# A change to a kernel

A Trainium2 kernel in raw Bass. Each change is traced through the code before it is run; then its result is given, and at the end why.

## The inputs

From the reference program:

~~~python
D_MODEL = 1024
BATCH = 1
SEQ = 512
DEPTH = 1
N_MIXERS = 2
MEM_LEN = 256
D_FF = 2752
LN_EPS = 1e-5
ALPHA = (2 * DEPTH) ** 0.25
BETA_INIT = (8 * DEPTH) ** -0.25
GDN_HEADS = 6
GDN_DK = 128
GDN_DV = 128
GDN_W = GDN_HEADS * GDN_DV
GDN_CONV = 4
GDN_CHUNK = 64
DSA_HEADS = 12
DSA_DH = 64
DSA_W = DSA_HEADS * DSA_DH
DSA_KV_RANK = 256
IDX_HEADS = 8
IDX_DIM = 64
TOPK_MAX = 256
Q_BLOCK = 128
MEM_HEADS = 4
MEM_DH = 64
MEM_W = MEM_HEADS * MEM_DH
GDN_IN = 4 * GDN_W + 2 * GDN_HEADS + MEM_W
DSA_IN = DSA_W + DSA_KV_RANK + IDX_HEADS * IDX_DIM + IDX_DIM + IDX_HEADS + MEM_W
MIX_OUT = GDN_W + MEM_W
kernel_name = "hybrid_gdn_dsa_macaron_deepnorm"
~~~

The reference program's inputs, by name, type and shape:

~~~text
x: float32 [1, 512, 1024]
mem: float32 [1, 256, 1024]
l0_ffn1_w_in: float32 [1024, 5504]
l0_ffn1_w_out: float32 [2752, 1024]
l0_ln1_g: float32 [1024]
l0_ln1_b: float32 [1024]
l0_w_in: float32 [1024, 3340]
l0_conv_w: float32 [4, 2304]
l0_a_log: float32 [6]
l0_dt_bias: float32 [6]
l0_onorm_g: float32 [128]
l0_w_mem_kv: float32 [1024, 512]
l0_w_o: float32 [1024, 1024]
l0_ln2_g: float32 [1024]
l0_ln2_b: float32 [1024]
l0_ffn2_w_in: float32 [1024, 5504]
l0_ffn2_w_out: float32 [2752, 1024]
l0_ln3_g: float32 [1024]
l0_ln3_b: float32 [1024]
l1_ffn1_w_in: float32 [1024, 5504]
l1_ffn1_w_out: float32 [2752, 1024]
l1_ln1_g: float32 [1024]
l1_ln1_b: float32 [1024]
l1_w_in: float32 [1024, 1864]
l1_kv_norm_g: float32 [256]
l1_w_uk: float32 [12, 64, 256]
l1_w_uv: float32 [12, 256, 64]
l1_kidx_ln_g: float32 [64]
l1_kidx_ln_b: float32 [64]
l1_w_mem_kv: float32 [1024, 512]
l1_w_o: float32 [1024, 1024]
l1_ln2_g: float32 [1024]
l1_ln2_b: float32 [1024]
l1_ffn2_w_in: float32 [1024, 5504]
l1_ffn2_w_out: float32 [2752, 1024]
l1_ln3_g: float32 [1024]
l1_ln3_b: float32 [1024]
~~~

## The kernel

This version passes the check below. Parts that the changes do not touch are left out, as marked.

~~~python
from contextlib import ExitStack
import concourse.bass as bass
from concourse import mybir
P = 128
T = 512
D = 1024
F = 2752
KC = D // P
TC = T // P
FC = F // P
FR = F - FC * P
NB_IN = 2 * FC + 1
NB_OUT = FC + 1
RING = 4
ALPHA = 2.0 ** 0.25
LN_EPS = 1e-5
H = 6
G = 2
HG = H // G
TAPS = 4
LEVELS = 7
M = 256
MC = M // P
# ... lines 24 to 29 stand in the diff
ALU = mybir.AluOpType
ACT = mybir.ActivationFunctionType
# ... lines 32 to 40 stand in the diff
        def sb(name, shape, dt=F32):
            return ctx.enter_context(nc.sbuf_tensor(name, shape, dt))
        def sem(name):
            return ctx.enter_context(nc.semaphore(name))
        w_raw = sb("w_raw", [P, RING, D])
        w_hi = sb("w_hi", [P, RING, D], F32R)
        w_lo = sb("w_lo", [P, RING, D], F32R)
        xT_hi = sb("xT_hi", [P, KC, T], F32R)
        xT_lo = sb("xT_lo", [P, KC, T], F32R)
# ... lines 50 to 52 left out
        ident = sb("ident", [P, P])
# ... lines 54 to 62 left out
        shift = sb("shift", [P, TC])
        wba = sb("wba", [P, KC, NBA])
        wba_hi = sb("wba_hi", [P, KC, NBA], F32R)
        wba_lo = sb("wba_lo", [P, KC, NBA], F32R)
        conv_rows = sb("conv_rows", [TAPS * 3 * H, P])
        conv_w = sb("conv_w", [P, TAPS, 3 * H])
        onorm = sb("onorm", [P, 1])
# ... lines 70 to 76 stand in the diff
            return nc.alloc_sbuf_tensor_at(name, shape, dt, offset=zoff + offset)
        z = placed("z", 0, [P, TC, D])
        memT_hi = placed("memT_hi", 0, [P, KC, M], F32R)
        memT_lo = placed("memT_lo", 8192, [P, KC, M], F32R)
        HREG = 16384
        h = placed("h", HREG, [P, FC + 1, T])
        h_hi = placed("h_hi", HREG + 45056, [P, RING, T], F32R)
        h_lo = placed("h_lo", HREG + 53248, [P, RING, T], F32R)
        silu_g = placed("silu_g", HREG + 61440, [P, 2, T])
        chan = placed("chan", HREG, [P, NC, T])
        qm = placed("qm", HREG + 49152, [P, 2, T])
# ... lines 88 to 97 stand in the diff
        decay = group_buffers("decay", 0)
        amat = group_buffers("amat", 2 * UB)
        qk = group_buffers("qk", 4 * UB)
# ... lines 101 to 103 left out
        invT = group_buffers("invT", HREG + 57344)
# ... lines 105 to 111 left out
        ps = ctx.enter_context(nc.psum_tensor("ps", [P, 8, T], F32))
# ... lines 113 to 115 left out
        block_done = sem("block_done")
# ... lines 117 to 128 left out
        small_loaded = sem("small_loaded")
# ... lines 130 to 134 left out
        xT_hi_ready = sem("xT_hi_ready")
        xT_lo_ready = sem("xT_lo_ready")
        const_ready = sem("const_ready")
# ... lines 138 to 145 stand in the diff
        conv_step = sem("conv_step")
        conv_done = sem("conv_done")
        chan_ready = sem("chan_ready")
        gate_ready = sem("gate_ready")
# ... lines 150 to 156 stand in the diff
        probT_ready = sem("probT_ready")
        pv_done = sem("pv_done")
        cat_hi_ready = sem("cat_hi_ready")
        cat_lo_ready = sem("cat_lo_ready")
        col_vec = sem("col_vec")
# ... lines 162 to 164 left out
        gcol_ready = sem("gcol_ready")
# ... lines 166 to 196 left out
        def by_k(n, width=P):
            return w_raw[:, n % RING, :].rearrange("p (k c) -> p k c", k=KC)[:, :, 0:width]
# ... lines 199 to 202 left out
        def by_tokens(m):
            return ps[:, 2 * m:2 * m + 2, :].rearrange("p b (k t) -> p (b k) t", t=P)
        def col(j):
            return cols[:, j, :]
        def col_ht(j):
            return cols[:, j, :].rearrange("p (h t) -> p h t", h=H)
# ... lines 209 to 227 left out
        def _(sp):
            def load(n, dst, src, i=0):
                if n >= RING:
                    sp.wait_ge(hi_ready, n - RING + 1 + RING * i)
                    sp.wait_ge(lo_ready, n - RING + 1 + RING * i)
                sp.dma_start(dst, src).then_inc(raw_loaded[n % RING], 16)
            def load_x(m):
                sp.dma_start(z[:, m, :], a["x"][0, m * P:(m + 1) * P, :]).then_inc(x_loaded[m], 16)
            def ffn_loads(base, w_in, w_out):
# ... lines 237 to 261 left out
                with sp.Fori(0, FC // RING) as i:
                    for j in range(RING):
                        load(n + j, w_raw[:, (n + j) % RING, :], out_rows[:, bass.ds(i * RING + j, 1), :], i)
                for f in range(FC // RING * RING, FC):
                    load(n + f, w_raw[:, (n + f) % RING, :], out_rows[:, f, :])
# ... lines 267 to 280 stand in the diff
            ffn_loads(FFN2, a["l0_ffn2_w_in"], a["l0_ffn2_w_out"])
            for m in range(TC):
                sp.wait_ge(xtok_ready, 2 * TC + m + 1)
                sp.dma_start(out[0, m * P:(m + 1) * P, :], z[:, m, :]).then_inc(out_stored, 16)
            sp.wait_ge(out_stored, 16 * TC)
        @block.gpsimd
        def _(pool):
            made = [0]
            def step(ins):
                made[0] += 1
                ins.then_inc(const_ready, 1)
                pool.wait_ge(const_ready, made[0])
# ... lines 293 to 299 left out
            pool.dma_start(wba[:, :, :], a["l0_w_in"].rearrange("(k p) c -> p k c", p=P)[:, :, NC * P:NC * P + NBA])\
                .then_inc(small_loaded, 16)
            pool.dma_start(conv_rows[:, :], a["l0_conv_w"].rearrange("j (c p) -> (j c) p", p=P)).then_inc(small_loaded, 16)
            pool.dma_start(onorm[:, :], a["l0_onorm_g"].rearrange("(p o) -> p o", o=1)).then_inc(small_loaded, 16)
            pool.dma_start(a_log[:, :], a["l0_a_log"].partition_broadcast(P)).then_inc(small_loaded, 16)
            pool.dma_start(dt_bias[:, :], a["l0_dt_bias"].partition_broadcast(P)).then_inc(small_loaded, 16)
# ... lines 306 to 326 left out
            def scale_residual(L):
                for m in range(TC):
# ... lines 329 to 332 left out
                    pool.tensor_scalar(ax[:, m, :], z[:, m, :], ALPHA, 1.0, ALU.mult, ALU.mult).then_inc(ax_ready, 1)
            def add_bias(L):
                for m in range(TC):
                    pool.wait_ge(gained, TC * (L - 1) + m + 1)
                    pool.tensor_tensor(z[:, m, :], z[:, m, :], ln_b[:, :], ALU.add).then_inc(xtok_ready, 1)
            def load_gb(L, g, b):
                pool.wait_ge(xtok_ready, TC * L)
                pool.dma_start(ln_g[:, :], g.partition_broadcast(P)).then_inc(gb_loaded, 16)
                pool.dma_start(ln_b[:, :], b.partition_broadcast(P)).then_inc(gb_loaded, 16)
            scale_residual(0)
# ... lines 343 to 358 stand in the diff
                for g in range(G):
                    pool.wait_ge(decay_ready, nth(t, g))
                    pool.tensor_tensor(amat[g][:, :, :], decay[g][:, :, :], mask3(below[:, :]), ALU.mult)
                    if t:
                        pool.wait_ge(o_done, nth(t - 1, g))
                    pool.tensor_tensor(qk[g][:, :, :], decay[g][:, :, :], mask3(tri[:, :]), ALU.mult).then_inc(masks_ready, 1)
                    pool.wait_ge(egrow_ready, nth(t, g))
                    pool.tensor_tensor(qdec[g][:, :, :], qdec[g][:, :, :], group_tiles(NQ, g, t), ALU.mult).then_inc(qdec_ready, 1)
                for lev in range(LEVELS):
                    for g in range(G):
# ... lines 369 to 376 left out
                        pool.tensor_tensor(part[g][lev % 2][:, :, :], amat[g][:, :, :], mask3(level[:, lev, :]),
                                           ALU.mult).then_inc(part_ready, 1)
# ... lines 379 to 382 left out
        def _(act):
            def w_split_hi(n, i=0, rows=P):
                act.wait_ge(raw_loaded[n % RING], raw_count(n) + 16 * i)
                if n >= RING:
                    act.wait_ge(block_done, n - RING + 1 + RING * i)
                act.activation(w_hi[0:rows, n % RING, :], w_raw[0:rows, n % RING, :], ACT.Copy).then_inc(hi_ready, 1)
# ... lines 389 to 456 left out
            act.wait_ge(const_ready, 3)
            boundary(0, FFN1)
            act.wait_ge(small_loaded, 16 * 5)
            act.activation(wba_hi[:, :, :], wba[:, :, :], ACT.Copy).then_inc(ba_split, 1)
            ffn(FFN1, 0)
            boundary(1, MIX)
            def mem_hi(c):
                act.wait_ge(mem_psum, c + 1)
# ... lines 465 to 533 stand in the diff
                    act.wait_ge(grow_done, nth(t, g))
                    if t:
                        act.wait_ge(o_done, nth(t - 1, g))
                    for j in range(HG):
                        ins = act.activation(decay[g][:, j, :], bank3(g, 0)[:, j, :], ACT.Abs, bias=unit(NEGG, g * HG + j, t))
                    ins.then_inc(dist_ready, 1)
                    act.activation(qdec[g][:, :, :], bank3(g, 0), ACT.Exp).then_inc(egrow_ready, 1)
                    act.wait_ge(dist_ready, nth(t, g))
                    act.activation(decay[g][:, :, :], decay[g][:, :, :], ACT.Exp, scale=-1.0).then_inc(decay_ready, 1)
                for g in range(G):
                    act.wait_ge(kq_done, nth(t, g))
                    act.wait_ge(masks_ready, nth(t, g))
                    for j in range(HG):
                        ins = act.activation(decay[g][:, j, :], bank3(g, 3)[:, j, :], ACT.Copy, scale=unit(EDEC, g * HG + j, t))
                    ins.then_inc(kdec_ready, 1)
                    act.wait_ge(vT_done, nth(t, g))
                    for j in range(HG):
                        ins = act.activation(rhs[g][:, j, :], bank3(g, 0)[:, j, :], ACT.Copy, scale=unit(BR, g * HG + j, t))
                    ins.then_inc(vb_ready, 1)
                for lev in range(1, LEVELS):
                    for g in range(G):
                        act.wait_ge(quart_done, nth_level(t, g, lev, 1))
                        act.activation(quart[g][:, :, :], bank3(g, 1), ACT.Copy).then_inc(quart_ready, 1)
                for g in range(G):
                    act.wait_ge(u_done, nth(t, g))
                    act.activation(quart[g][:, :, :], bank3(g, 1), ACT.Copy).then_inc(u_ready, 1)
                for g in range(G):
# ... lines 561 to 566 stand in the diff
            column(col(RO), col(RO), ACT.Sqrt, 5)
            for hh in range(H):
                act.wait_ge(oT_ready, hh + 1)
                act.activation(xT_hi[:, hh, :], chan[:, NG + hh, :], ACT.Copy).then_inc(cat_hi_ready, 1)
            for k in range(RING, KC):
                w_split_hi(WO + k)
# ... lines 573 to 576 left out
        def _(dve):
            steps = [0]
            def then_next(ins):
                steps[0] += 1
                ins.then_inc(dve_step, 1)
                dve.wait_ge(dve_step, steps[0])
            def w_split_lo(n, i=0, rows=P):
                dve.wait_ge(hi_ready, n + 1 + RING * i)
                dve.tensor_tensor(w_lo[0:rows, n % RING, :], w_raw[0:rows, n % RING, :],
                                  w_hi[0:rows, n % RING, :].bitcast(F32), ALU.subtract).then_inc(lo_ready, 1)
            def transposed_lo(L, m):
                dve.wait_ge(xT_hi_ready, TC * L + m + 1)
                dve.tensor_tensor(xT_lo[:, :, m * P:(m + 1) * P], by_tokens(m),
                                  xT_hi[:, :, m * P:(m + 1) * P].bitcast(F32), ALU.subtract).then_inc(xT_lo_ready, 1)
            def ffn(base, hb):
                def gated(f, i=0, rows=P):
                    dve.wait_ge(silu_ready, hb + f + 1 + 2 * i)
                    if rows == P:
                        dve.wait_ge(block_done, base + 2 * f + 2 + RING * i)
# ... lines 596 to 630 left out
            def boundary(L, n0, factor=1.0):
# ... lines 632 to 646 left out
                def gain(m):
                    dve.wait_ge(normed, TC * (L - 1) + m + 1)
                    ins = dve.tensor_tensor(z[:, m, :], z[:, m, :], ln_g[:, :], ALU.mult)
# ... lines 650 to 678 left out
                w_split_lo(n0 + 2)
                w_split_lo(n0 + 3)
                transposed_lo(L, 3)
            boundary(0, FFN1)
            dve.wait_ge(ba_split, 1)
# ... lines 684 to 779 stand in the diff
                    dve.wait_ge(masks_ready, nth(t, g))
                    for j in range(HG):
                        ins = dve.scalar_tensor_tensor(amat[g][:, j, :], bank3(g, 1)[:, j, :], unit(BR2, g * HG + j, t),
                                                       amat[g][:, j, :], ALU.mult, ALU.mult)
                    ins.then_inc(a_ready, 1)
                    dve.tensor_tensor(qk[g][:, :, :], bank3(g, 2), qk[g][:, :, :], ALU.mult).then_inc(qk_ready, 1)
# ... lines 786 to 793 left out
                for lev in range(1, LEVELS):
                    for g in range(G):
                        dve.wait_ge(double_done, nth_level(t, g, lev, 1))
                        ins = dve.tensor_tensor(invT[g][:, :, :], invT[g][:, :, :], bank3(g, 2), ALU.subtract)
                        if lev < LEVELS - 1:
                            ins = dve.tensor_tensor(inv[g][:, :, :], inv[g][:, :, :], bank3(g, 3), ALU.subtract)
                        ins.then_inc(inv_ready, 1)
                if t:
                    for g in range(G):
                        dve.wait_ge(ks_done, nth(t - 1, g))
                        dve.wait_ge(vb_ready, nth(t, g))
                        for j in range(HG):
                            ins = dve.scalar_tensor_tensor(rhs[g][:, j, :], bank3(g, 0)[:, j, :], unit(NBG, g * HG + j, t),
                                                           rhs[g][:, j, :], ALU.mult, ALU.add)
                        ins.then_inc(rhs_ready, 1)
                if t < TC - 1:
                    for g in range(G):
                        dve.wait_ge(supd_done, nth(t, g))
                        dve.wait_ge(o_done, nth(t, g))
                        if t == 0:
                            ins = dve.tensor_copy(state[:, g * HG:(g + 1) * HG, :], bank3(g, 2))
                        else:
                            for j in range(HG):
                                ins = dve.scalar_tensor_tensor(state[:, g * HG + j, :], state[:, g * HG + j, :], unit(EGL, g * HG + j, t),
                                                               bank3(g, 2)[:, j, :], ALU.mult, ALU.add)
                        ins.then_inc(state_ready, 1)
            dve.wait_ge(o_ready, nth(TC - 1, G - 1))
            dve.scalar_tensor_tensor(col(RO), col(SS), 1.0 / P, col(EPSQ), ALU.mult, ALU.add).then_inc(col_vec, 1)
            dve.wait_ge(col_act, 9)
            then_next(dve.reciprocal(col(RO), col(RO)))
            for hh in range(H):
                for t in range(TC):
                    ins = dve.tensor_scalar(tile(NV + hh, t), tile(NV + hh, t), unit(RO, hh, t), None, ALU.mult)
                ins.then_inc(on_ready, 1)
            dve.wait_ge(gate_ready, H)
# ... lines 829 to 835 stand in the diff
                w_split_lo(WO + k)
            boundary(2, FFN2, 1.0)
            ffn(FFN2, FC + 1)
            boundary(3, None, 0.5)
        @block.tensor
        def _(pe):
# ... lines 842 to 845 left out
            def split_mms(dst, w, x, first=True, last=True):
                pe.matmul(dst, w[0], x[0], start=first, stop=False)
                pe.matmul(dst, w[0], x[1], start=False, stop=False)
                return pe.matmul(dst, w[1], x[0], start=False, stop=last)
# ... lines 850 to 852 left out
            def project(n, bank, i=0, part=None):
                block_ready(n, i)
                s = n % RING
                ts = slice(0, T) if part is None else slice(part * T // 2, (part + 1) * T // 2)
                for k in range(KC):
                    ks = slice(k * P, (k + 1) * P)
                    mm = split_mms(ps[:, bank, ts], (w_hi[:, s, ks], w_lo[:, s, ks]), (xT_hi[:, k, ts], xT_lo[:, k, ts]),
                                   k == 0, k == KC - 1)
                if part != 0:
                    mm.then_inc(block_done, 1)
# ... lines 863 to 907 left out
            def ffn(base, hb):
# ... lines 909 to 925 left out
                def out_block(f, i=0):
# ... lines 927 to 932 left out
                    mm.then_inc(block_done, 1)
# ... lines 934 to 947 left out
                    finish(nb + f0, m, blocks, lambda b: acts(f0 + b, P if f0 + b < FC else FR), FR)
                return fin
            pe.wait_ge(const_ready, 2)
# ... lines 951 to 965 stand in the diff
                else:
                    pe.wait_ge(memT_lo_ready, c)
                for k in range(KC):
                    mm = pe.transpose(by_tokens(3)[:, k, :], mem_tok[:, c, k * P:(k + 1) * P], ident[:, :])
                mm.then_inc(mem_psum, 1)
# ... lines 971 to 1004 stand in the diff
                                       (memT_hi[:, k, :], memT_lo[:, k, :]), k == 0, k == KC - 1)
                else:
                    for c in range(MC):
                        for k in range(KC):
                            ks, cs = slice(k * P, (k + 1) * P), slice(c * P, (c + 1) * P)
# ... lines 1010 to 1054 stand in the diff
                        pe.wait_ge(vb_ready, nth(0, g))
                    if t > 1:
                        pe.wait_ge(rhs_ready, nth(t - 2, g))
                    for j in range(HG):
                        mm = pe.matmul(bank3(g, 0)[:, j, :], unit(DEC, g * HG + j, t).to_broadcast([P, P]), tri[:, :],
                                       start=True, stop=True)
                    mm.then_inc(grow_done, 1)
                for g in range(G):
# ... lines 1063 to 1066 left out
                    for j in range(HG):
                        hh = g * HG + j
# ... lines 1069 to 1096 left out
                if t:
                    for g in range(G):
                        pe.wait_ge(vb_ready, nth(t, g))
                        for j in range(HG):
                            hh = g * HG + j
# ... lines 1102 to 1112 left out
                for g in range(G):
# ... lines 1114 to 1119 left out
                    for j in range(HG):
                        hh = g * HG + j
                        if t:
                            pe.matmul(bank3(g, 3)[:, j, :], qdec[g][:, j, :], state[:, hh, :], start=True, stop=False)
                        mm = pe.matmul(bank3(g, 3)[:, j, :], qk[g][:, j, :], quart[g][:, j, :], start=(t == 0), stop=True)
                    mm.then_inc(o_done, 1)
            pe.wait_ge(o_ready, nth(TC - 1, G - 1))
            for hh in range(H):
                pe.wait_ge(on_ready, hh + 1)
# ... lines 1129 to 1135 stand in the diff
                block_ready(WO + k)
                for m in range(TC):
                    mm = out_mms(WO + k, m, heads(k), k == 0, False)
                mm.then_inc(block_done, 1)
            boundary(2, lambda m, blocks: finish(WO + RING, m, blocks, lambda b: heads(RING + b)), FFN2)
# ... lines 1141 to 1159 left out
~~~

## The check

Each version is built for the chip and then run in the instruction-level simulator with its race detector on. The run must end, and the outputs must be finite and agree with the reference within bounds. A version can fail by a data race, a semaphore race, a deadlock, NaN or inf, wrong values, a read of memory that it has not written, or a refusal by the build. The simulator fills memory that was never written with NaN and refuses most reads of bytes that still belong to an earlier tile.

## Change 1, to the kernel above

~~~diff
--- before.py
+++ after.py
@@ -24,6 +24,7 @@
 MDH = 64
 NQ, NK, NV, NG = 0, H, 2 * H, 3 * H
 NC = 4 * H
+HP = 2
 NBA = 2 * H
 F32 = mybir.dt.float32
 F32R = mybir.dt.float32r
@@ -32,9 +33,11 @@
 AX = mybir.AxisListType
 FFN1 = 0
 MIX = FFN1 + NB_IN + NB_OUT
-QM = MIX + NC
-KV = QM + 2
-WO = KV + 4
+GATE = MIX
+QM = GATE + H
+KV = QM + HP
+QKV = KV + 2 * HP
+WO = QKV + 3 * H
 FFN2 = WO + KC
 def build(nc, a, out):
     with ExitStack() as ctx:
@@ -70,7 +73,9 @@
         a_log = sb("a_log", [P, H])
         dt_bias = sb("dt_bias", [P, H])
         cols = sb("cols", [P, 29, H * TC])
-        small = sb("small", [P, 8, 2])
+        neg_max = sb("neg_max", [P, 2, 2 * HP])
+        prob_sum = sb("prob_sum", [P, 2 * HP])
+        qm_now = sb("qm_now", [P, HP, P])
         zoff = (nc.sbuf_base + 31) // 32 * 32
         sb("fence", [P, 16384 + 65536 + 9216 + 32], mybir.dt.uint8)
         def placed(name, offset, shape, dt=F32):
@@ -88,10 +93,11 @@
         km = placed("km", HREG + 53248, [P, 2, M])
         vm = placed("vm", HREG + 55296, [P, MC, M])
         sq = placed("sq", HREG + 57344, [P, 2, T])
-        prob = placed("prob", HREG + 61440, [P, 2, 2, M])
+        prob = placed("prob", HREG + 61440, [P, 2 * HP, M])
+        ba_rows = placed("ba_rows", HREG + 61440, [NBA, T])
         EXT = HREG + 65536
         mem_tok = placed("mem_tok", EXT, [P, MC, D])
-        probT = placed("probT", EXT, [P, 2, 2 * MC, P])
+        probT = placed("probT", EXT, [P, 2 * HP * MC, P])
         UB = HG * P * 4
         def group_buffers(name, offset):
             return [placed(f"{name}{g}", offset + g * UB, [P, HG, P]) for g in range(G)]
@@ -138,8 +144,11 @@
         out_stored = sem("out_stored")
         ba_split = sem("ba_split")
         conv_psum = sem("conv_psum")
-        conv_w_ready = sem("conv_w_ready")
         ba_done = sem("ba_done")
+        ba_copied = sem("ba_copied")
+        baT_done = sem("baT_done")
+        qm_copied = sem("qm_copied")
+        mem_o_ready = sem("mem_o_ready")
         mem_psum = sem("mem_psum")
         memT_hi_ready = sem("memT_hi_ready")
         memT_lo_ready = sem("memT_lo_ready")
@@ -150,7 +159,9 @@
         sq_ready = sem("sq_ready")
         ssq_done = sem("ssq_done")
         scores_done = sem("scores_done")
+        max_ready = sem("max_ready")
         negmax_ready = sem("negmax_ready")
+        recip_ready = sem("recip_ready")
         exp_ready = sem("exp_ready")
         prob_ready = sem("prob_ready")
         probT_done = sem("probT_done")
@@ -267,14 +278,18 @@
                 load(n + FC, w_raw[0:FR, (n + FC) % RING, :], w_out[FC * P:F, :])
             ffn_loads(FFN1, a["l0_ffn1_w_in"], a["l0_ffn1_w_out"])
             mix_cols = a["l0_w_in"].rearrange("(k p) c -> p k c", p=P)
-            with sp.Fori(0, NC // RING) as i:
-                for j in range(RING):
-                    load(MIX + j, by_k(MIX + j), mix_cols[:, :, bass.ds((i * RING + j) * P, P)], i)
-            for j in range(2):
+            for c in range(H):
+                load(GATE + c, by_k(GATE + c), mix_cols[:, :, (NG + c) * P:(NG + c + 1) * P])
+            for j in range(HP):
                 load(QM + j, by_k(QM + j), mix_cols[:, :, NC * P + NBA + j * P:NC * P + NBA + (j + 1) * P])
             kv_cols = a["l0_w_mem_kv"].rearrange("(k p) c -> p k c", p=P)
-            for j in range(4):
+            for j in range(2 * HP):
                 load(KV + j, by_k(KV + j), kv_cols[:, :, j * P:(j + 1) * P])
+            with sp.Fori(0, 3 * H // RING) as i:
+                for j in range(RING):
+                    load(QKV + j, by_k(QKV + j), mix_cols[:, :, bass.ds((i * RING + j) * P, P)], i)
+            for c in range(3 * H // RING * RING, 3 * H):
+                load(QKV + c, by_k(QKV + c), mix_cols[:, :, c * P:(c + 1) * P])
             o_rows = a["l0_w_o"].rearrange("(k p) d -> p k d", p=P)
             for k in range(KC):
                 load(WO + k, w_raw[:, (WO + k) % RING, :], o_rows[:, k, :])
@@ -343,16 +358,25 @@
             add_bias(1)
             scale_residual(1)
             load_gb(1, a["l0_ln2_g"], a["l0_ln2_b"])
+            pool.wait_ge(small_loaded, 16 * 5)
+            for hh in range(H):
+                pool.wait_ge(chan_ready, hh + 1)
+                pool.tensor_scalar(chan[:, NG + hh, :], chan[:, NG + hh, :], onorm[:, 0:1], 1.0,
+                                   ALU.mult, ALU.mult).then_inc(gate_ready, 1)
+            def queries(t):
+                if t:
+                    pool.wait_ge(scores_done, t)
+                else:
+                    pool.wait_ge(chan_ready, H + HP)
+                pool.tensor_copy(qm_now[:, :, :], qm[:, :, t * P:(t + 1) * P]).then_inc(qm_copied, 1)
+            queries(0)
             for c in range(2 * H):
-                pool.wait_ge(chan_ready, c + 1)
+                if c % RING == 2:
+                    queries(c // RING + 1)
+                pool.wait_ge(chan_ready, QKV - MIX + c + 1)
                 if c >= 2:
                     pool.wait_ge(ssq_done, c - 1)
                 pool.tensor_tensor(sq[:, c % 2, :], chan[:, c, :], chan[:, c, :], ALU.mult).then_inc(sq_ready, 1)
-            pool.wait_ge(small_loaded, 16 * 5)
-            for hh in range(H):
-                pool.wait_ge(chan_ready, NG + hh + 1)
-                pool.tensor_scalar(chan[:, NG + hh, :], chan[:, NG + hh, :], onorm[:, 0:1], 1.0,
-                                   ALU.mult, ALU.mult).then_inc(gate_ready, 1)
             def mask3(m):
                 return m.unsqueeze(1).to_broadcast([P, HG, P])
             for t in range(TC):
@@ -465,69 +489,72 @@
                 if c == 0:
                     act.wait_ge(ax_ready, 2 * TC)
                 act.activation(memT_hi[:, :, c * P:(c + 1) * P], by_tokens(3), ACT.Copy).then_inc(memT_hi_ready, 1)
+            def gate(c):
+                act.wait_ge(block_done, GATE + c + 1)
+                act.activation(chan[:, NG + c, :], ps[:, c if c < RING else c % 2, :], ACT.Silu).then_inc(chan_ready, 1)
+                w_split_hi(GATE + c + RING)
             def channel(c, i=0):
-                if c < NG:
-                    act.wait_ge(conv_done, c + 1 + RING * i)
-                    dst = chan[:, c, :] if isinstance(i, int) else chan[:, bass.ds(c + RING * i, 1), :]
-                    act.activation(dst, dst, ACT.Silu).then_inc(chan_ready, 1)
-                elif c < NC:
-                    act.wait_ge(block_done, MIX + c + 1 + RING * i)
-                    act.activation(chan[:, c, :], ps[:, c % 4, :], ACT.Silu).then_inc(chan_ready, 1)
-                elif c < NC + 2:
-                    act.wait_ge(block_done, MIX + c + 1)
-                    act.activation(qm[:, c - NC, :], ps[:, c % 4, :], ACT.Copy).then_inc(chan_ready, 1)
-                w_split_hi(MIX + c + 4, i)
-            channel(0)
-            mem_hi(0)
-            channel(1)
-            channel(2)
-            channel(3)
-            mem_hi(1)
-            with act.Fori(0, 3) as i:
-                for j in range(RING):
-                    channel(RING + j, i)
-            for c in range(4 * RING, NC + 2):
-                channel(c)
-            for j in range(4):
-                act.wait_ge(block_done, KV + j + 1)
-                if j < 2:
-                    act.activation(km[:, j, :], ps[:, (NC + 2 + j) % 4, 0:M], ACT.Copy).then_inc(chan_ready, 1)
-                else:
-                    act.activation(vm[:, :, (j - 2) * P:(j - 1) * P], ps[:, (NC + 2 + j) % 4, 0:M].rearrange("p (c n) -> p c n", c=MC),
-                                   ACT.Copy).then_inc(chan_ready, 1)
-                w_split_hi(WO + j)
+                w_split_hi(QKV + c + RING, i)
+                act.wait_ge(conv_done, c + 1 + RING * i)
+                dst = chan[:, c, :] if isinstance(i, int) else chan[:, bass.ds(c + RING * i, 1), :]
+                act.activation(dst, dst, ACT.Silu).then_inc(chan_ready, 1)
             def column(dst, src, func, need, scale=1.0):
                 act.wait_ge(col_vec, need)
                 act.activation(dst, src, func, scale=scale).then_inc(col_act, 1)
-            column(col(EA), col(AA), ACT.Exp, 1)
-            column(col(EB), col(BC), ACT.Exp, 1, -1.0)
-            column(a_log[:, :], a_log[:, :], ACT.Exp, 1)
-            column(col(LNU), col(U1), ACT.Ln, 2)
+            for c in range(3):
+                gate(c)
+            mem_hi(0)
+            for c in range(3, H):
+                gate(c)
+            mem_hi(1)
+            for j in range(HP):
+                act.wait_ge(block_done, QM + j + 1)
+                act.activation(qm[:, j, :], ps[:, j % 2, :], ACT.Copy).then_inc(chan_ready, 1)
+                w_split_hi(QM + j + RING)
+                if j == 0:
+                    column(col(EA), col(AA), ACT.Exp, 1)
+                    column(col(EB), col(BC), ACT.Exp, 1, -1.0)
+                    column(a_log[:, :], a_log[:, :], ACT.Exp, 1)
+            for j in range(2 * HP):
+                act.wait_ge(block_done, KV + j + 1)
+                if j < HP:
+                    act.activation(km[:, j, :], ps[:, j % 2, 0:M], ACT.Copy).then_inc(chan_ready, 1)
+                else:
+                    act.activation(vm[:, :, (j - HP) * P:(j - HP + 1) * P], ps[:, j % 2, 0:M].rearrange("p (c n) -> p c n", c=MC),
+                                   ACT.Copy).then_inc(chan_ready, 1)
+                w_split_hi(KV + j + RING)
+                if j == 0:
+                    column(col(LNU), col(U1), ACT.Ln, 2)
             act.wait_ge(gcol_ready, 1)
             column(col(EG), col(GCUM), ACT.Exp, 2)
             column(col(EGL), col(GL), ACT.Exp, 2)
             column(col(EDEC), col(DGL), ACT.Exp, 2)
+            def attend(c, i=0):
+                act.wait_ge(negmax_ready, i + 1)
+                for e in range(2):
+                    for hp in range(HP):
+                        u = e * HP + hp
+                        ins = act.activation(prob[:, u, :], ps[:, 4 + e, hp * M:(hp + 1) * M], ACT.Exp,
+                                             bias=neg_max[:, 1, u:u + 1], scale=MDH ** -0.5, accum_out=prob_sum[:, u:u + 1])
+                ins.then_inc(exp_ready, 1)
+                k = i if c == 2 else 0
+                channel(c, k)
+                channel(c + 1, k)
+                act.wait_ge(probT_done, i + 1)
+                act.activation(probT[:, :, :], by_tokens(3), ACT.Copy).then_inc(probT_ready, 1)
+                channel(c + 2, k)
+                act.wait_ge(pv_done, i + 1)
+                act.activation(qm[:, :, bass.ds(i * P, P)], ps[:, 3, 0:HP * P].rearrange("p (h n) -> p h n", h=HP), ACT.Copy)\
+                    .then_inc(mem_o_ready, 1)
+                channel(c + 3, k)
+            channel(0)
+            channel(1)
+            with act.Fori(0, TC - 1) as i:
+                attend(2, i)
+            attend(3 * H - RING, TC - 1)
             column(col(RR), col(R2), ACT.Sqrt, 3)
-            def exps(s):
-                act.wait_ge(negmax_ready, s + 1)
-                if s >= 2:
-                    act.wait_ge(probT_done, s - 1)
-                for e in range(2):
-                    ins = act.activation(prob[:, s % 2, e, :], ps[:, 4 + 2 * (s % 2) + e, 0:M], ACT.Exp,
-                                         bias=small[:, 2 + s % 2, e:e + 1], scale=MDH ** -0.5,
-                                         accum_out=small[:, 4 + s % 2, e:e + 1])
-                ins.then_inc(exp_ready, 1)
-            exps(0)
-            for s in range(2 * TC):
-                if s + 1 < 2 * TC:
-                    exps(s + 1)
-                t, hp = divmod(s, 2)
-                act.wait_ge(probT_done, s + 1)
-                if s >= 2:
-                    act.wait_ge(pv_done, s - 1)
-                act.activation(probT[:, s % 2, :, :].rearrange("p c n -> p (c n)"), ps[:, 0, :], ACT.Copy).then_inc(probT_ready, 1)
-                act.wait_ge(pv_done, s + 1)
-                act.activation(xT_hi[:, H + hp, t * P:(t + 1) * P], ps[:, 1, 0:P], ACT.Copy).then_inc(cat_hi_ready, 1)
+            act.wait_ge(mem_o_ready, TC)
+            act.activation(xT_hi[:, H:KC, :], qm[:, :, :], ACT.Copy).then_inc(cat_hi_ready, 1)
             act.wait_ge(col_vec, 4)
             for t in range(TC):
                 for g in range(G):
@@ -561,6 +588,8 @@
                     act.wait_ge(o_done, nth(t, g))
                     if t:
                         act.wait_ge(o_ready, nth(t - 1, g))
+                    else:
+                        act.wait_ge(cat_lo_ready, 1)
                     for j in range(HG):
                         act.activation(squares[:, g * HG + j, :], bank3(g, 3)[:, j, :], ACT.Square, accum_out=unit(SS, g * HG + j, t))
                     act.activation(group_tiles(NV, g, t), bank3(g, 3), ACT.Copy).then_inc(o_ready, 1)
@@ -684,96 +713,99 @@
             dve.tensor_tensor(wba_lo[:, :, :], wba[:, :, :], wba_hi[:, :, :].bitcast(F32), ALU.subtract).then_inc(ba_split, 1)
             ffn(FFN1, 0)
             boundary(1, MIX, 0.5)
-            dve.wait_ge(conv_psum, 1)
-            then_next(dve.tensor_copy(conv_w[:, :, :].rearrange("p j c -> p (j c)"), ps[:, 5, 0:TAPS * 3 * H]))
-            dve.wait_ge(ba_done, 1)
-            ba = ps[:, 4, 0:TC * NBA].rearrange("p (t w h) -> p w h t", t=TC, w=2)
-            dve.tensor_copy(col_ht(BC), ba[:, 0])
-            then_next(dve.tensor_tensor(col_ht(GA), ba[:, 1], dt_bias[:, :].unsqueeze(2).to_broadcast([P, H, TC]), ALU.add))
-            dve.scalar_tensor_tensor(col(AA), col(GA), -1.0, col(GA), ALU.mult, ALU.min).then_inc(col_vec, 1)
             def mem_lo(c):
                 dve.wait_ge(memT_hi_ready, c + 1)
                 dve.tensor_tensor(memT_lo[:, :, c * P:(c + 1) * P], by_tokens(3),
                                   memT_hi[:, :, c * P:(c + 1) * P].bitcast(F32), ALU.subtract).then_inc(memT_lo_ready, 1)
             def conv(c, i=0):
-                if c >= NG:
-                    w_split_lo(MIX + c + 4, i)
-                    return
-                dve.wait_ge(block_done, MIX + c + 1 + RING * i)
+                dve.wait_ge(block_done, QKV + c + 1 + RING * i)
                 at = c if isinstance(i, int) else bass.ds(c + RING * i, 1)
                 def y(s):
                     return chan[:, at, s:T]
                 def tap(j):
                     return conv_w[:, j, c:c + 1] if isinstance(i, int) else conv_w[:, j, bass.ds(c + RING * i, 1)]
                 for s in range(TAPS):
-                    src = ps[:, c % 4, 0:T - s]
+                    src = ps[:, c % 2, 0:T - s]
                     if s == 0:
                         ins = dve.tensor_scalar(y(0), src, tap(TAPS - 1), None, ALU.mult)
                     else:
                         dve.wait_ge(conv_step, (TAPS - 1) * (c + (0 if isinstance(i, int) else RING * i)) + s)
                         ins = dve.scalar_tensor_tensor(y(s), src, tap(TAPS - 1 - s), y(s), ALU.mult, ALU.add)
                     ins.then_inc(conv_step if s < TAPS - 1 else conv_done, 1)
-                w_split_lo(MIX + c + 4, i)
-            conv(0)
+                w_split_lo(QKV + c + RING, i)
+            for c in range(3):
+                w_split_lo(GATE + c + RING)
             mem_lo(0)
-            conv(1)
-            conv(2)
-            conv(3)
+            w_split_lo(GATE + 3 + RING)
+            dve.wait_ge(conv_psum, 1)
+            dve.tensor_copy(conv_w[:, :, :].rearrange("p j c -> p (j c)"), ps[:, 5, 0:TAPS * 3 * H])
+            dve.wait_ge(ba_done, 1)
+            dve.tensor_copy(ba_rows[:, :], ps[0:NBA, 4, :]).then_inc(ba_copied, 1)
+            w_split_lo(GATE + 4 + RING)
+            w_split_lo(GATE + 5 + RING)
             mem_lo(1)
-            with dve.Fori(0, 3) as i:
-                for j in range(RING):
-                    conv(RING + j, i)
-            for c in range(4 * RING, NC + 2):
-                conv(c)
-            for j in range(RING):
-                w_split_lo(WO + j)
+            dve.wait_ge(baT_done, 1)
+            ba = ps[:, 5, P:P + TC * NBA].rearrange("p (t w h) -> p w h t", t=TC, w=2)
+            dve.tensor_copy(col_ht(BC), ba[:, 0])
+            then_next(dve.tensor_tensor(col_ht(GA), ba[:, 1], dt_bias[:, :].unsqueeze(2).to_broadcast([P, H, TC]), ALU.add))
+            dve.scalar_tensor_tensor(col(AA), col(GA), -1.0, col(GA), ALU.mult, ALU.min).then_inc(col_vec, 1)
+            w_split_lo(QM + RING)
+            w_split_lo(QM + 1 + RING)
             dve.wait_ge(col_act, 3)
             dve.tensor_scalar(col(U1), col(EA), 1.0, None, ALU.add).then_inc(col_vec, 1)
             then_next(dve.tensor_scalar(col(EB1), col(EB), 1.0, None, ALU.add))
             then_next(dve.reciprocal(col(BETA), col(EB1)))
+            dve.wait_ge(col_vec, 2)
             then_next(dve.scalar_tensor_tensor(col(CORR), col(U1), 1.0, col(EA), ALU.subtract, ALU.subtract))
             then_next(dve.reciprocal(col(RU), col(U1)))
             then_next(dve.tensor_tensor(col(CORR), col(CORR), col(RU), ALU.mult))
+            w_split_lo(KV + RING)
+            w_split_lo(KV + 1 + RING)
             dve.wait_ge(col_act, 4)
             then_next(dve.tensor_tensor(col(SP), col(LNU), col(CORR), ALU.subtract))
             then_next(dve.scalar_tensor_tensor(col(SP), col(GA), 0.0, col(SP), ALU.max, ALU.add))
             dve.scalar_tensor_tensor(col_ht(DEC), col_ht(SP), -1.0, a_log[:, :].unsqueeze(2).to_broadcast([P, H, TC]),
                                      ALU.mult, ALU.mult).then_inc(g_ready, 1)
+            w_split_lo(KV + 2 + RING)
             dve.wait_ge(gcum_done, 1)
             dve.tensor_copy(col(GCUM), ps[:, 4, 64:64 + H * TC])
             then_next(dve.tensor_copy(col(GL), ps[:, 4, 96:96 + H * TC]))
             dve.tensor_scalar(col(NEGG), col(GCUM), -1.0, None, ALU.mult)
             dve.tensor_tensor(col(DGL), col(GL), col(GCUM), ALU.subtract).then_inc(gcol_ready, 1)
-            dve.wait_ge(ssq_done, 2 * H)
-            ssq = ps[:, 5, 128:128 + 2 * H * TC]
-            then_next(dve.tensor_scalar(col(KK), ssq[:, H * TC:2 * H * TC], 1e-6, None, ALU.add))
-            dve.reciprocal(col(R2), col(KK)).then_inc(col_vec, 1)
-            then_next(dve.tensor_scalar(col(EPSQ), ssq[:, 0:H * TC], 1e-6, LN_EPS * P, ALU.add, ALU.mult))
+            w_split_lo(KV + 3 + RING)
+            def attend(c, i=0):
+                k = i if c == 2 else 0
+                dve.wait_ge(scores_done, i + 1)
+                dve.tensor_reduce(neg_max[:, 0, :], ps[:, 4:6, :].rearrange("p e (h m) -> p (e h) m", h=HP), AX.X, ALU.max)\
+                    .then_inc(max_ready, 1)
+                dve.wait_ge(max_ready, i + 1)
+                dve.tensor_scalar(neg_max[:, 1, :], neg_max[:, 0, :], -(MDH ** -0.5), None, ALU.mult).then_inc(negmax_ready, 1)
+                conv(c, k)
+                dve.wait_ge(exp_ready, i + 1)
+                dve.reciprocal(prob_sum[:, :], prob_sum[:, :]).then_inc(recip_ready, 1)
+                dve.wait_ge(recip_ready, i + 1)
+                dve.tensor_tensor(prob[:, :, :], prob[:, :, :], prob_sum[:, :].unsqueeze(2).to_broadcast([P, 2 * HP, M]),
+                                  ALU.mult).then_inc(prob_ready, 1)
+                for j in range(1, RING):
+                    conv(c + j, k)
+                    if c > 2 and j == 1:
+                        dve.wait_ge(ssq_done, 2 * H)
+                        then_next(dve.tensor_scalar(col(KK), ssq[:, H * TC:2 * H * TC], 1e-6, None, ALU.add))
+                        dve.reciprocal(col(R2), col(KK)).then_inc(col_vec, 1)
+                        then_next(dve.tensor_scalar(col(EPSQ), ssq[:, 0:H * TC], 1e-6, LN_EPS * P, ALU.add, ALU.mult))
+            ssq = ps[:, 2, 0:2 * H * TC]
+            conv(0)
+            conv(1)
+            with dve.Fori(0, TC - 1) as i:
+                attend(2, i)
+            attend(3 * H - RING, TC - 1)
             dve.wait_ge(col_act, 8)
             dve.tensor_tensor(col(BR), col(BETA), col(RR), ALU.mult)
+            dve.wait_ge(col_vec, 3)
             then_next(dve.tensor_tensor(col(BR2), col(BETA), col(R2), ALU.mult))
             dve.scalar_tensor_tensor(col(NBG), col(BR2), -1.0, col(EG), ALU.mult, ALU.mult).then_inc(col_vec, 1)
-            def negmax(s):
-                dve.wait_ge(scores_done, s + 1)
-                if s >= 2:
-                    dve.wait_ge(exp_ready, s - 1)
-                then_next(dve.tensor_reduce(small[:, 6 + s % 2, :], ps[:, 4 + 2 * (s % 2):6 + 2 * (s % 2), 0:M],
-                                            AX.X, ALU.max))
-                dve.tensor_scalar(small[:, 2 + s % 2, :], small[:, 6 + s % 2, :], -(MDH ** -0.5), None, ALU.mult)\
-                    .then_inc(negmax_ready, 1)
-            negmax(0)
-            for s in range(2 * TC):
-                if s + 1 < 2 * TC:
-                    negmax(s + 1)
-                t, hp = divmod(s, 2)
-                dve.wait_ge(exp_ready, s + 1)
-                then_next(dve.reciprocal(small[:, 4 + s % 2, :], small[:, 4 + s % 2, :]))
-                for e in range(2):
-                    ins = dve.tensor_scalar(prob[:, s % 2, e, :], prob[:, s % 2, e, :], small[:, 4 + s % 2, e:e + 1], None, ALU.mult)
-                ins.then_inc(prob_ready, 1)
-                dve.wait_ge(cat_hi_ready, s + 1)
-                dve.tensor_tensor(xT_lo[:, H + hp, t * P:(t + 1) * P], ps[:, 1, 0:P],
-                                  xT_hi[:, H + hp, t * P:(t + 1) * P].bitcast(F32), ALU.subtract).then_inc(cat_lo_ready, 1)
+            dve.wait_ge(cat_hi_ready, 1)
+            dve.tensor_tensor(xT_lo[:, H:KC, :], qm[:, :, :], xT_hi[:, H:KC, :].bitcast(F32), ALU.subtract).then_inc(cat_lo_ready, 1)
             for t in range(TC):
                 for g in range(G):
                     dve.wait_ge(kq_done, nth(t, g))
@@ -829,7 +861,7 @@
             for hh in range(H):
                 dve.wait_ge(oT_done, hh + 1)
                 dve.tensor_tensor(chan[:, NG + hh, :], chan[:, NG + hh, :], ps[:, hh, :], ALU.mult).then_inc(oT_ready, 1)
-                dve.wait_ge(cat_hi_ready, 2 * TC + hh + 1)
+                dve.wait_ge(cat_hi_ready, hh + 2)
                 dve.tensor_tensor(xT_lo[:, hh, :], chan[:, NG + hh, :], xT_hi[:, hh, :].bitcast(F32), ALU.subtract)\
                     .then_inc(cat_lo_ready, 1)
             for k in range(RING, KC):
@@ -951,15 +983,6 @@
             boundary(0, None, FFN1)
             fin = ffn(FFN1, 0)
             boundary(1, fin, MIX)
-            pe.wait_ge(ba_split, 2)
-            pe.wait_ge(const_ready, 4)
-            pe.transpose(ps[:, 5, 0:TAPS * 3 * H], conv_rows[:, :], ident[0:TAPS * 3 * H, 0:TAPS * 3 * H]).then_inc(conv_psum, 1)
-            for t in range(TC):
-                for k in range(KC):
-                    ts = slice(t * P, (t + 1) * P)
-                    mm = split_mms(ps[:, 4, t * NBA:(t + 1) * NBA], (xT_hi[:, k, ts], xT_lo[:, k, ts]),
-                                   (wba_hi[:, k, :], wba_lo[:, k, :]), k == 0, k == KC - 1)
-            mm.then_inc(ba_done, 1)
             def mem_transposes(c):
                 if c == 0:
                     pe.wait_ge(mem_loaded, 16)
@@ -971,34 +994,40 @@
             def sums(c, i=0):
                 pe.wait_ge(sq_ready, c + 1 + RING * i)
                 for t in range(TC):
-                    at = 128 + c * TC + t
-                    dst = ps[:, 5, at:at + 1] if isinstance(i, int) else ps[:, 5, bass.ds(at + RING * TC * i, 1)]
+                    at = c * TC + t
+                    dst = ps[:, 2, at:at + 1] if isinstance(i, int) else ps[:, 2, bass.ds(at + RING * TC * i, 1)]
                     mm = pe.matmul(dst, sq[:, c % 2, t * P:(t + 1) * P], ones[:, 0:1], start=True, stop=True)
                 mm.then_inc(ssq_done, 1)
-            def channel(c, i=0):
-                if c >= RING:
-                    pe.wait_ge(chan_ready, c - RING + 1 + RING * i)
-                project(MIX + c, c % 4, i)
+            def block_to_bank(c, i=0):
+                pe.wait_ge(chan_ready, c - 1 + RING * i)
+                project(MIX + c, c % 2, i)
             mem_transposes(0)
-            sums(0)
-            sums(1)
+            pe.wait_ge(chan_ready, 1)
+            project(GATE + 4, 0)
+            pe.wait_ge(ba_split, 2)
+            pe.wait_ge(const_ready, 4)
+            pe.transpose(ps[:, 5, 0:TAPS * 3 * H], conv_rows[:, :], ident[0:TAPS * 3 * H, 0:TAPS * 3 * H]).then_inc(conv_psum, 1)
+            for k in range(KC):
+                mm = split_mms(ps[0:NBA, 4, :], (wba_hi[:, k, :], wba_lo[:, k, :]), (xT_hi[:, k, :], xT_lo[:, k, :]),
+                               k == 0, k == KC - 1)
+            mm.then_inc(ba_done, 1)
             mem_transposes(1)
-            with pe.Fori(0, 2) as i:
-                for j in range(RING):
-                    channel(RING + j, i)
-                    sums(RING + j - 2, i)
-            for c in range(3 * RING, NC + 2):
-                channel(c)
-                if c - 2 < 2 * H:
-                    sums(c - 2)
+            pe.wait_ge(chan_ready, 2)
+            project(GATE + 5, 1)
+            pe.wait_ge(ba_copied, 1)
+            for t in range(TC):
+                mm = pe.transpose(ps[:, 5, P + t * NBA:P + (t + 1) * NBA], ba_rows[:, t * P:(t + 1) * P], ident[0:NBA, 0:NBA])
+            mm.then_inc(baT_done, 1)
+            for j in range(HP):
+                block_to_bank(QM - MIX + j)
             pe.wait_ge(memT_lo_ready, 2)
-            for j in range(4):
+            for j in range(2 * HP):
                 n = KV + j
-                b = (NC + 2 + j) % 4
-                pe.wait_ge(chan_ready, NC + 2 + j - RING + 1)
+                b = j % 2
+                pe.wait_ge(chan_ready, n - MIX - 1)
                 block_ready(n)
                 s = n % RING
-                if j < 2:
+                if j < HP:
                     for k in range(KC):
                         ks = slice(k * P, (k + 1) * P)
                         mm = split_mms(ps[:, b, 0:M], (w_hi[:, s, ks], w_lo[:, s, ks]),
@@ -1010,45 +1039,50 @@
                             mm = split_mms(ps[:, b, cs], (memT_hi[:, k, cs], memT_lo[:, k, cs]),
                                            (w_hi[:, s, ks], w_lo[:, s, ks]), k == 0, k == KC - 1)
                 mm.then_inc(block_done, 1)
+            block_to_bank(QKV - MIX)
             pe.wait_ge(g_ready, 1)
             pe.wait_ge(const_ready, 6)
             pe.matmul(ps[:, 4, 64:64 + H * TC], tri[:, :], col(DEC), start=True, stop=True)
             pe.matmul(ps[:, 4, 96:96 + H * TC], ones[:, :], col(DEC), start=True, stop=True).then_inc(gcum_done, 1)
-            def scores(s):
-                t, hp = divmod(s, 2)
-                if s >= 2:
-                    pe.wait_ge(exp_ready, s - 1)
-                for e in range(2):
-                    rows = slice(e * MDH, (e + 1) * MDH)
-                    mm = pe.matmul(ps[:, 4 + 2 * (s % 2) + e, 0:M], qm[rows, hp, t * P:(t + 1) * P], km[rows, hp, :],
-                                   start=True, stop=True)
+            block_to_bank(QKV - MIX + 1)
+            pe.wait_ge(gcol_ready, 1)
+            def attend(c, i=0):
+                k = i if c == 2 else 0
+                b = QKV - MIX + c
+                pe.wait_ge(qm_copied, i + 1)
+                for hp in range(HP):
+                    for e in range(2):
+                        rows = slice(e * MDH, (e + 1) * MDH)
+                        mm = pe.matmul(ps[:, 4 + e, hp * M:(hp + 1) * M], qm_now[rows, hp, :], km[rows, hp, :],
+                                       start=True, stop=True)
                 mm.then_inc(scores_done, 1)
-            pe.wait_ge(chan_ready, NC + 6)
-            pe.wait_ge(gcol_ready, 1)
+                for j in range(RING):
+                    block_to_bank(b + j, k)
+                    if c == 2:
+                        sums(j, i)
+                    elif j < 2:
+                        sums(c - 2 + j)
+                    if j == 1:
+                        pe.wait_ge(prob_ready, i + 1)
+                        for u in range(2 * HP):
+                            for m in range(MC):
+                                mm = pe.transpose(by_tokens(3)[:, u * MC + m, :], prob[:, u, m * P:(m + 1) * P], ident[:, :])
+                        mm.then_inc(probT_done, 1)
+                    if j == 2:
+                        pe.wait_ge(probT_ready, i + 1)
+                        for hp in range(HP):
+                            for e in range(2):
+                                for m in range(MC):
+                                    mm = pe.matmul(ps[e * MDH:(e + 1) * MDH, 3, hp * P:(hp + 1) * P],
+                                                   vm[:, m, (2 * hp + e) * MDH:(2 * hp + e + 1) * MDH],
+                                                   probT[:, (e * HP + hp) * MC + m, :], start=(m == 0), stop=(m == MC - 1))
+                        mm.then_inc(pv_done, 1)
+            with pe.Fori(0, TC - 1) as i:
+                attend(2, i)
+            attend(3 * H - RING, TC - 1)
+            pe.wait_ge(mem_o_ready, TC)
+            pe.wait_ge(conv_done, 3 * H)
             pe.wait_ge(col_vec, 4)
-            scores(0)
-            scores(1)
-            for s in range(2 * TC):
-                t, hp = divmod(s, 2)
-                pe.wait_ge(prob_ready, s + 1)
-                if s:
-                    pe.wait_ge(probT_ready, s)
-                for e in range(2):
-                    for c in range(MC):
-                        q = e * MC + c
-                        mm = pe.transpose(ps[:, 0, q * P:(q + 1) * P], prob[:, s % 2, e, c * P:(c + 1) * P], ident[:, :])
-                mm.then_inc(probT_done, 1)
-                if s + 2 < 2 * TC:
-                    scores(s + 2)
-                pe.wait_ge(probT_ready, s + 1)
-                if s:
-                    pe.wait_ge(cat_lo_ready, s)
-                for e in range(2):
-                    for c in range(MC):
-                        mm = pe.matmul(ps[e * MDH:(e + 1) * MDH, 1, 0:P], vm[:, c, (2 * hp + e) * MDH:(2 * hp + e + 1) * MDH],
-                                       probT[:, s % 2, e * MC + c, :], start=(c == 0), stop=(c == MC - 1))
-                mm.then_inc(pv_done, 1)
-            pe.wait_ge(cat_lo_ready, 2 * TC)
             for t in range(TC):
                 for g in range(G):
                     if t == 1:
@@ -1129,7 +1163,7 @@
                 for t in range(TC):
                     mm = pe.transpose(ps[:, hh, t * P:(t + 1) * P], tile(NV + hh, t), ident[:, :])
                 mm.then_inc(oT_done, 1)
-            pe.wait_ge(cat_lo_ready, 2 * TC + H)
+            pe.wait_ge(cat_lo_ready, 1 + H)
             def heads(k):
                 return xT_hi[:, k, :], xT_lo[:, k, :]
             for k in range(RING):
~~~

### Trace

1. The hunks in order.
 - Constants: HP=2, GATE, QM, KV, QKV, WO renumbered.
 - Buffers: `small` becomes `neg_max`, `prob_sum`, `qm_now`; `prob`, `probT` reshaped; `ba_rows` placed at HREG+61440.
 - Semaphores: `conv_w_ready` dropped; `ba_copied`, `baT_done`, `qm_copied`, `mem_o_ready`, `max_ready`, `recip_ready` added.
 - SP: loads in order gate, qm, kv, qkv.
 - Pool: gate gains first, `queries(t)`, then squares into `sq`.
 - ACT: `gate`, `channel`, columns, `attend`, one copy into `xT_hi[:, H:KC]`; an added wait on `cat_lo_ready`.
 - DVE: `ba_rows` copy, columns interleaved, `attend`, ssq read from bank 2, one `xT_lo` subtraction; the later `cat_hi_ready` count becomes hh+2.
 - PE: ba with swapped operands into bank 4, transposes into bank 5, projections alternating banks 0 and 1, sums into bank 2, `attend` using banks 3 to 7; the cat count becomes 1+H.

2. Numbering. NB_IN=43 and NB_OUT=22, so MIX=GATE=65, QM=71, KV=73, QKV=77, WO=95, FFN2=103. SP loads 6+2+4+16+2=30 blocks before WO, and 65+30=95. Consistent.

3. Counts of `chan_ready`: gates give 1 to 6, qm 7 and 8, kv 9 to 12, and qkv channel c gives 13+c. `block_to_bank(c)` waits c-1. For c=14 that is 13, channel 0's silu, which follows the DVE's read of bank 0. For the last block, c=29, it is 28, channel 15, the previous owner of bank 1. Parity holds, since conv reads `ps[:, c % 2, ...]` and (12+c)%2 equals c%2. Reuse is ordered.

4. Ring order. ACT splits GATE+4 to +9 in the gates, KV+2 and +3 in qm, QKV+0 to +3 in kv, then QKV+4+c; channel 17 gives 98, WO+3. DVE follows the same order. `w_split_hi` precedes the `conv_done` wait in `channel`, so the DVE's `w_split_lo` inside conv is not held by its own result.

5. Does the prologue lock? PE runs mem_transposes(0), GATE+4, conv and ba, mem_transposes(1), which needs `memT_lo_ready` 1, then GATE+5. ACT's gate(5) comes before mem_hi(1), and the PE does not need mem_hi(1) until `memT_lo_ready` 2, after both qm blocks. EA waits `col_vec` 1, set after `baT_done`, which the PE reaches before QM. LNU waits `col_vec` 2; the DVE gets there after lo QM+5, whose hi precedes the column. `gcum_done` comes after QKV+0, whose lo was made at KV+4. It moves.

6. ba operands. Stationary is [128,12], moving [128,512], output [12,512] in one bank. The transposes put [128,12] pieces at columns 128 to 175 of bank 5. The `conv_w` copy out of bank 5 precedes the `ba_rows` copy on the strictly FIFO Vector queue, and the PE waits `ba_copied`. `ba_rows` is overlaid by `prob` only after `negmax_ready`, later in DVE order than the `baT_done` wait. Those bytes are safe.

7. attend, i=0, for buffers. Scores fill banks 4 and 5 after `gcol_ready` 1, so the gcum columns have been read. The DVE reduces them, ACT exponentiates, and the PE rewrites them only after `prob_ready`. Banks 6 and 7 are rewritten after the previous `probT_ready`. Bank 3 is rewritten after `probT_ready` i+1, which ACT issues after its previous copy out of bank 3. `qm_now` is rewritten after `scores_done` t; ACT overwrites tile i of `qm` after `pv_done`, long after Pool's copy. No open pair here.

8. attend, i=0, for progress. PE block 14 needs `chan_ready` 13, and sums(0) needs `sq_ready` 1, which Pool gives after channel 0. sums(1) needs 2. Block 16 needs `chan_ready` 15; ACT's channel(2) needs conv(2), which the DVE runs right after negmax. sums(2) needs 3; Pool at c=2 first does queries(1), with `scores_done` 1 already there. Then `probT_ready` 1, pv, block 17 and sums(3). The trip ends.

9. The middle trip i=1 uses blocks 18 to 21 and sums 4 to 7, with Pool's queries(2) at c=6. Trip i=2 uses blocks 22 to 25 and sums 8 to 11, with queries(3) at c=10. After three trips the PE has run sums twelve times, so `sq_ready` has been awaited up to 11+1=12. Pool's `for c in range(2 * H)` makes exactly twelve increments.

10. What does the last call do? `attend(3 * H - RING, TC - 1)` has c=14. For j=0, after `block_to_bank(26)`, the branch `elif j < 2: sums(c - 2 + j)` runs sums(12), whose first line is `pe.wait_ge(sq_ready, 13)`. The only printed increment of `sq_ready` is on Pool's `sq` multiply, which stops at c=11. Does Pool give more later? Its next work is the main loop, waiting on `decay_ready`, which ACT issues after `grow_done`, which the PE issues after this attend. A thirteenth increment never comes.

11. Could the static loop be one trip shorter, making 12 and 13 a correct tail? `Fori(0, FC // RING)` covers 20 blocks with a tail starting at 20, so the end is exclusive and `Fori(0, TC - 1)` makes three trips. The sums there are not lagged: `sums(j, i)` begins at 0. The tail indices would be 12 and 13, beyond the twelve query and key channels. The wait cannot be met.

12. The rest, briefly. The DVE's `ssq_done` wait of 12 is met. Its conv(16) waits `block_done` QKV+17, that is PE block j=2, behind the stuck wait. ACT waits `probT_done` 4, also behind it. All engines stop. The main-loop entry (`mem_o_ready`, `conv_done`, `col_vec` 4, the last following ACT's silu of channel 17 through `col_act` 8) would have covered the channels. The placement of `squares` is left out, so its overlay with `qm` rests on left-out lines.

13. SBUF. `small` gives back 64 bytes; `neg_max`, `prob_sum` and `qm_now` take 32+16+1024. Growth is about 1 KiB and the total cannot be formed from the printed lines. The new operands are in legal memories: Pool touches only SBUF.

14. Weighing. No race or illegal operand was found before the last attend. The wait for `sq_ready` 13 is unmet on every schedule, so the forecast is a hang: the Tensor queue stops in sums(12), and the other engines wait behind it.

Verdict before the run: it deadlocks (chance of passing: 3 in 100).

### Result

The version deadlocked.

~~~text
DeadlockException: Deadlock detected!
simulate(): machine quiescent with 44 timeline(s) still parked — deadlock:
  core 0 I-1262: parked on SemWait { wait: SyncWait { sync_type: semaphore, id: 106, ant_name: Some("block_done"), wait_mode: sem_ge_imm, wait_value: Some(93), wait_reg: None }, receive_overhead_ns: 8 }
  core 0 I-2524: parked on SemWait { wait: SyncWait { sync_type: semaphore, id: 106, ant_name: Some("block_done"), wait_mode: sem_ge_imm, wait_value: Some(93), wait_reg: None }, receive_overhead_ns: 7 }
[cut]
~~~

## Trying a fix

Step 10 found this fault. The cut message shows two waits for `block_done` 93, matching DVE `conv(15)` and ACT's split of block 96; block 92 lies behind `sums(12)`. The repair drops `elif j < 2`, since three trips already sum all twelve channels; no other printed call repeats it.

~~~diff
--- before.py
+++ after.py
@@ -1061,6 +1061,4 @@
                     if c == 2:
                         sums(j, i)
-                    elif j < 2:
-                        sums(c - 2 + j)
                     if j == 1:
                         pe.wait_ge(prob_ready, i + 1)
~~~

The last `attend` no longer waits for `sq_ready` 13, so blocks 92 to 94 can follow and `ssq_done` ends at the awaited 12. Bank 2 keeps its twelve channels' sums. No space or count changes. The risk is a fault that the hang hid in the main loop, such as a left-out buffer overlaying `qm`; a pass is likely. Chance of passing: 85 in 100.

The patched version passed the check.

The pass confirms that no other fault caught by the check was hidden behind the deadlock; the patched version was not run on a chip. The patch cures the fault. It adds no order and gives up nothing of the change, because the removed calls named no query or key channel. The forecast's buffer overlaying `qm` rested on left-out lines. The printed code shows no other place to mend.

## Why change 1 failed

A wait for at least a count can pass only if the program's increments add up to that count; here each adds 1, and the printed code gives both totals, thirteen awaited against twelve made. Before the change, `sums(0)`, `sums(1)`, two looped trips of four and the guard `if c - 2 < 2 * H:` made exactly twelve calls. On a chip the wait would hang too (not run): the Trainium skill's page "Debugging Trainium Hangs" lists unsatisfiable semaphore waits as a cause.

The trace in hindsight. The forecast was right. Step 10 decided it, and step 11 rightly ruled out a shorter loop. Step 12 is false in two places. "Its conv(16) waits `block_done` QKV+17": the Vector engine never gets there, since it stops in `conv(15)`. "ACT waits `probT_done` 4": before that wait, the Scalar engine stops in `channel(15)`, at the split of block 96. The step's "The DVE's `ssq_done` wait of 12 is met" holds only of the count: that wait stands after `conv(15)`, so the Vector engine never reaches it. The step also rested the overlay of `squares` and `qm` on left-out lines; the patched version's pass meets no fault there.

To carry over. When a lagged software pipeline is rewritten so that the loop handles the consumer without lag, total the consumer's calls over loop and tail, and compare them with the producer's increments before trusting the tail's indices.
